# A change to a kernel

A Trainium2 kernel in raw Bass for eight cores. Each change is traced through the code before it is run; then its result is given, and at the end why.

## The inputs

From the reference program:

~~~python
D_MODEL = 2048
BATCH = 1
SEQ = 2048
DEPTH = 1
CHUNK = 64
N_META = 16
D_MIX = D_MODEL
HEAD_DIM = 64
D_ATTN = D_MIX // 2
N_HEADS = D_ATTN // HEAD_DIM
N_KV_HEADS = max(1, N_HEADS // 8)
Q_PER_KV = N_HEADS // N_KV_HEADS
D_KV = N_KV_HEADS * HEAD_DIM
WINDOW = 128
WINDOW_CHUNKS = WINDOW // CHUNK
D_POOL = D_MIX - D_ATTN
POOL_SIZES = (2, 4, 8, 16)
N_POOL_GROUPS = len(POOL_SIZES)
POOL_GROUP = D_POOL // N_POOL_GROUPS
D_IN = D_ATTN + 2 * D_KV + D_ATTN + 2 * D_POOL
ROPE_THETA = 10000.0
EPS = 1e-5
NEG = -1e30
kernel_name = "hybrid_swa_sink_pool_meta_block"
_drawn_inputs = setup_inputs
def setup_inputs(seed: int = 0) -> dict:
    key = jax.random.key(seed)
    ks = jax.random.split(key, 10)
    f32 = jnp.float32
    x = jax.random.normal(ks[0], (BATCH, SEQ, D_MODEL), f32)
    meta_tokens = jax.random.normal(ks[1], (N_META, D_MODEL), f32)
    norm_gain = 1.0 + 0.02 * jax.random.normal(ks[2], (DEPTH, D_MODEL), f32)
    w_in = jax.random.normal(ks[3], (DEPTH, D_MODEL, D_IN), f32) * D_MODEL ** -0.5
    attn_sinks = 0.5 * jax.random.normal(ks[4], (DEPTH, N_HEADS), f32)
    pool_w = jax.random.normal(ks[5], (DEPTH, N_POOL_GROUPS, POOL_GROUP, POOL_GROUP), f32) * POOL_GROUP ** -0.5
    pool_scale = 1.0 + 0.1 * jax.random.normal(ks[6], (DEPTH, D_POOL), f32)
    w_out = jax.random.normal(ks[7], (DEPTH, D_MIX, D_MODEL), f32) * D_MIX ** -0.5
    final_norm_gain = 1.0 + 0.02 * jax.random.normal(ks[8], (D_MODEL,), f32)
    return {"x": x, "meta_tokens": meta_tokens, "norm_gain": norm_gain, "w_in": w_in,
            "attn_sinks": attn_sinks, "pool_w": pool_w, "pool_scale": pool_scale,
            "w_out": w_out, "final_norm_gain": final_norm_gain}
def setup_inputs(seed=0):
    import zlib
    import numpy as np
    out = dict(_drawn_inputs(seed))
    spreads = {}
    factors = {'meta_tokens': 2.91, 'norm_gain': 5.422, 'attn_sinks': 8.0, 'final_norm_gain': 2.86}
    for name, (base, spread) in spreads.items():
        noise = np.random.default_rng([zlib.crc32(name.encode()), seed]).standard_normal(out[name].shape)
        drawn = base * np.exp(spread * noise) if base else spread * noise
        out[name] = __import__('jax').numpy.asarray(drawn.astype(out[name].dtype))
    for name, factor in factors.items():
        out[name] = (out[name] * factor).astype(out[name].dtype)
    return out
~~~

## The kernel

This version passes the check below. Parts that the changes do not touch are left out, as marked.

~~~python
from contextlib import ExitStack
import concourse.bass as bass
import numpy as np
from concourse import mybir
F32 = mybir.dt.float32
F32R = mybir.dt.float32r
ALU = mybir.AluOpType
ACT = mybir.ActivationFunctionType
AX_X = mybir.AxisListType.X
ts = bass.ts
CORES = 8
P = 128
D = 2048
KT = D // P
SEQ = 2048
TOK = SEQ // CORES
TILES = TOK // P
META = 16
CHUNK = 64
DH = 64
HALF = DH // 2
HEADS = 16
# ... lines 23 to 28 left out
D_ATTN = HEADS * DH
D_POOL = D - D_ATTN
GROUPS = 4
GROUP = D_POOL // GROUPS
HIST = 16
HALO = P
COLS = HALO + TOK
# ... lines 36 to 39 left out
BANK = 512
COL_Q, COL_K = 0, D_ATTN
COL_GA = D_ATTN + 2 * KVH * DH
# ... lines 43 to 45 left out
UNIT = 1024
Q_UNITS = KT * BANK // UNIT
KV_COLS = 2 * KVH * DH
KV_UNITS = KT * KV_COLS // UNIT
U_TILES = D_POOL // P
U_UNITS = KT * P // UNIT
# ... lines 52 to 63 stand in the diff
    s.insert(s.index(("u", 6, 1)), ("pw", 0, 0))
    s.insert(s.index(("gate", A_TILES + 3, 0)), ("pw", 1, 0))
    s += [("out", c, i) for c in range(OUTS) for i in range(Q_UNITS)]
    return s
# ... lines 68 to 74 stand in the diff
GATE_END = [AT["gate", j, U_UNITS - 1] for j in range(GATES)]
FEATURES = [(kind, j) for kind, j, i in SEQUENCE if kind in ("u", "gate") and i == 0]
FEATURE_NO = {f: m for m, f in enumerate(FEATURES)}
OUT_END = [AT["out", c, Q_UNITS - 1] for c in range(OUTS)]
HALO_STEP = 4
HALO_STEPS = KT // HALO_STEP
RAW_RING, W_RING = 3, 4
# ... lines 82 to 85 left out
def slot_of(n):
    if n < AT_OUT:
        return n % W_RING
    i = (n - AT_OUT) % LAST_SLOTS
    return (AT_OUT + i) % W_RING if i < W_RING else i
def freed_by(n):
    if n < AT_OUT + W_RING:
        return n - W_RING + 1
    if n < AT_OUT + LAST_SLOTS:
        return AT_OUT
# ... lines 96 to 101 left out
    return EARLY // EARLY_RING + n // RAW_RING - EARLY // RAW_RING
def raw_freed_by(n):
    if n < EARLY:
        return n - EARLY_RING + 1
    if n < EARLY + RAW_RING:
# ... lines 107 to 113 stand in the diff
            ahead = min(LAST_SLOTS - 1, W_RING - 1 + (n - AT_OUT) // 2)
        end = min(UNITS, n + ahead + 1)
        times.append(range(done, end))
        done = max(done, end)
# ... lines 118 to 129 stand in the diff
MIX_AT = [max(PV_AT[2 * t + 1], SCORES_AT[-1] + 8) + 1 for t in range(TILES)]
POOLED_AT = [U_END[j] + 3 for j in range(U_TILES)]
POOLED_HIGH_AT = [POOLED_AT[j] if j < 4 else max(POOLED_AT[j], PW_AT[0] + 1) for j in range(U_TILES)]
X_SUMS = KT // 2 - 1 + HALO_STEPS - 1
SUM_ORDER = (("own", 1), ("halo", 1), ("own", 2), ("own", 3), ("halo", 2), ("own", 4), ("own", 5), ("own", 6),
             ("halo", 3), ("own", 7))
H_AT = [UNITS // 4 + 4 * i for i in range(2 * TILES)]
LAST_PIECES = [(0, slice(0, BANK)), (1, slice(0, BANK // 2)), (1, slice(BANK // 2, BANK))]
LAST_BANKS = (0, 1, 4)
# ... lines 139 to 145 stand in the diff
    ctx = ExitStack()
    with ctx:
        def sb(name, shape, dt=F32, where=ctx):
            return where.enter_context(nc.sbuf_tensor(name, shape, dt))
        def sem(name):
            return ctx.enter_context(nc.semaphore(name))
        raw = sb("raw", [P, RAW_RING, UNIT])
        wh = sb("wh", [P, W_RING, UNIT], F32R)
        wl = sb("wl", [P, W_RING, UNIT], F32R)
        h = sb("h", [P, TILES, D])
        region = ExitStack()
        xw_h = sb("xw_h", [P, EXTRA, UNIT], F32R, region)
        xw_l = sb("xw_l", [P, EXTRA, UNIT], F32R, region)
        region.close()
        act = sb("act", [P, KT, 2, COLS], F32R)
        act_h, act_l = act[:, :, 0, :], act[:, :, 1, :]
        region = ExitStack()
        q_tok = sb("q_tok", [P, TILES, D_ATTN], where=region)
        before = ExitStack()
        xt = sb("xt", [P, KT, TOK], where=before)
        halo_t = sb("halo_t", [P, KT, HALO], where=before)
        before.close()
        qhl = sb("qhl", [P, TILES, HEADS // 2, 2, DH], F32R, region)
        q_t = sb("q_t", [P, TILES, 2, HEADS, CHUNK], F32R, region)
        region.close()
        mix_h = sb("mix_h", [P, KT, TOK], F32R)
        mix_l = sb("mix_l", [P, KT, TOK], F32R)
        region = ExitStack()
        sq = sb("sq", [P, 2, TOK], where=region)
        sq_sum = sb("sq_sum", [P, 2, TOK], where=region)
        halo_sum = sb("halo_sum", [P, HALO_STEP, HALO], where=region)
        ones = sb("ones", [P, 2], where=region)
        region.close()
        region = ExitStack()
        dif_h = sb("dif_h", [P, 4, TOK], F32R, region)
        dif_l = sb("dif_l", [P, 4, TOK], F32R, region)
        region.close()
        h_squares = sb("h_squares", [P, TILES, 2, BANK])
        gate = sb("gate", [P, 2, TOK])
        tanh = sb("tanh", [P, 2, TOK])
        region = ExitStack()
        kv_tok = sb("kv_tok", [P, 1 + TILES, KV_COLS], where=region)
        k_twice = sb("k_twice", [P, 1 + TILES, KVH, 2, DH], where=region)
        k_cos = sb("k_cos", [P, 1 + TILES, KVH * DH], where=region)
        k_sin = sb("k_sin", [P, 1 + TILES, KVH * DH], where=region)
# ... lines 191 to 197 stand in the diff
        fg = sb("fg", [P, D], where=region)
        region.close()
        kwin_h = sb("kwin_h", [P, WINDOWS, KVH, KEYS], F32R)
        kwin_l = sb("kwin_l", [P, WINDOWS, KVH, KEYS], F32R)
        VCOLS = (2 * KVH + 1) * DH
# ... lines 203 to 216 left out
        gain_c = sb("gain_c", [P, KT])
        pscale = sb("pscale", [P, U_TILES])
        sink_c = sb("sink_c", [P, PAIRS])
        mask = sb("mask", [P, 1])
        stat = sb("stat", [P, 2, 7, PAIRS])
        nrm = sb("nrm", [P, 2, 1 + TILES])
        fin = sb("fin", [P, TILES, PARTS + 4])
        half_c = sb("half_c", [P, 1 + TILES])
# ... lines 225 to 231 stand in the diff
        w_high, w_low, unit_done, acc_done = sem("w_high"), sem("w_low"), sem("unit_done"), sem("acc_done")
# ... lines 233 to 239 stand in the diff
            sem("q_ev_v"))
        kv_evac, k_chain, k_rot, k_tp, k_hi, k_lo = (
            sem("kv_evac"), sem("k_chain"), sem("k_rot"), sem("k_tp"), sem("k_hi"), sem("k_lo"))
        v_moved, v_hi, v_lo = sem("v_moved"), sem("v_hi"), sem("v_lo")
        f_evac, u_sum, dif_ready, dif_hi, dif_lo = (
            sem("f_evac"), sem("u_sum"), sem("dif_ready"), sem("dif_hi"), sem("dif_lo"))
        y_evac, g_halves = sem("y_evac"), sem("g_halves")
        s_done, s_chain, max_ready, exp_done, r_ready, p_norm = (
            sem("s_done"), sem("s_chain"), sem("max_ready"), sem("exp_done"), sem("r_ready"), sem("p_norm"))
        p_tp, pm_hi, pt_hi, pt_lo, pv_done, pv_evac = (
            sem("p_tp"), sem("pm_hi"), sem("pt_hi"), sem("pt_lo"), sem("pv_done"), sem("pv_evac"))
        g_tanh, g_silu, att_hi, att_lo, mix_f, mix_hi, mix_lo = (
            sem("g_tanh"), sem("g_silu"), sem("att_hi"), sem("att_lo"), sem("mix_f"), sem("mix_hi"), sem("mix_lo"))
        fg_in, h_sum, h_sq, h_gain = sem("fg_in"), sem("h_sum"), sem("h_sq"), sem("h_gain")
        f_sum, f_base, f_ms, f_r, out_a, out_v, stored = (
            sem("f_sum"), sem("f_base"), sem("f_ms"), sem("f_r"), sem("out_a"), sem("out_v"), sem("stored"))
        rstd_b = sq[:].rearrange("p s c -> p (s c)")[:, 0:COLS].rearrange("p (t c) -> p t c", c=P)
        def out_bank(c, t):
            return 2 * ((c + 1) % 2) + t
        def fin_at(t, i):
            return fin[:, t, i:i + 1]
# ... lines 261 to 266 stand in the diff
        def split_slot(n, base, extra):
            s = slot_of(n)
            return base[:, s, :] if s < W_RING else extra[:, s - W_RING, :]
        def history(j):
# ... lines 271 to 273 left out
        def v_blocks(ap):
            return ap[..., DH:VCOLS].rearrange("p w (v d) -> p w v d", v=KVH)[..., 0:DH]
        def pad_v(v, first):
            return v[:].rearrange("p (t c) d -> p t c d", c=2)[:, :, first, :]
        def meta_v(v, row):
            return v[row:row + META, DH:VCOLS].rearrange("p (v d) -> p v d", v=KVH)[:, :, 0:DH]
        def key_parts(kwin):
            by_chunk = kwin[:].rearrange("p (t c) v k -> p c v t k", c=2)
            for v in range(KVH):
                for c in range(2):
                    lo = CHUNK * (c + 1)
                    yield (by_chunk[:, c, v, :, 0:BAND],
                           ps[:, 6 + v, lo:lo + TILES * P].rearrange("p (t k) -> p t k", t=TILES))
            for v in range(KVH):
                yield kwin[:, :, v, BAND:KEYS], ps[:, 6 + v, 0:META].unsqueeze(1).broadcast_to([P, WINDOWS, META])
        block = ctx.enter_context(nc.Block())
        @block.sync
        def _(sp):
            def load(n):
# ... lines 293 to 303 stand in the diff
                    sp.dma_start(halo_t[:, ts(i, HALO_STEP), :], x_halo_t[i]).then_inc(halo_in[i], 16)
                else:
                    sp.dma_start(xt[:, 2 * i:2 * i + 2, :], x_t[i]).then_inc(x_in[i], 16)
                load(n)
            consts = [(ident[:], ident_c), (rope[:], rope_c), (mask[:], mask_c), (pscale[:], pool_scale)]
            consts += [(sink_c[CHUNK * a:CHUNK * (a + 1), :], sinks[a:a + 1, :].broadcast_to([CHUNK, PAIRS]))
                       for a in range(2)]
            for dst, src in consts:
                sp.dma_start(dst, src).then_inc(const_in, 16)
            for n in range(AT_Q1, UNITS):
                load(n)
                if n in H_AT:
                    t, half = divmod(H_AT.index(n), 2)
                    if t == 0 and half == 0:
                        sp.wait_ge(w_low, EARLY)
                    cols = ts(half, D // 2)
                    sp.dma_start(h[:, t, cols], x_own[t, :, cols]).then_inc(h_in, 16)
                if n == AT_OUT:
                    sp.wait_ge(s_done, WINDOWS)
                    sp.dma_start(fg[:], fgain.broadcast_to([P, D])).then_inc(fg_in, 16)
            for t in range(TILES):
                for i, (scaled, c) in enumerate(((out_v, 2), (out_a, 0), (out_v, 3), (out_a, 1))):
                    sp.wait_ge(scaled, 2 * t + i // 2 + 1)
                    sp.dma_start(out[ts(t, P), ts(c, BANK)], h[:, t, ts(c, BANK)]).then_inc(stored, 16)
            sp.wait_ge(stored, 16 * OUTS * TILES)
        @block.gpsimd
        def _(pool):
# ... lines 331 to 333 left out
            for done, (rows, i) in enumerate(SUM_ORDER):
                if done:
                    pool.wait_ge(x_sums, done)
                if rows == "own":
                    pool.wait_ge(x_sq_act, i + 1)
                    first = xt[:, 0:2, :] if i == 1 else sq_sum[:]
                    nc.gpsimd.tensor_tensor(sq_sum[:], first, xt[:, 2 * i:2 * i + 2, :], ALU.add).then_inc(x_sums, 1)
                else:
                    pool.wait_ge(halo_sq, i + 1)
                    first = halo_t[:, 0:HALO_STEP, :] if i == 1 else halo_sum[:]
                    nc.gpsimd.tensor_tensor(halo_sum[:], first, halo_t[:, ts(i, HALO_STEP), :], ALU.add
                                            ).then_inc(x_sums, 1)
# ... lines 346 to 348 left out
            pool.wait_ge(x_ms, 1)
            nc.gpsimd.tensor_tensor(nrm[:, 1, :], nrm[:, 0, :], half_c[:], ALU.pow).then_inc(rstd_ready, 1)
            pool.wait_ge(rstd_ready, 1)
# ... lines 352 to 366 left out
            def divide(c):
                pool.wait_ge(r_ready, c + 1)
                for v in range(KVH):
                    js = slice(PPK * v, PPK * (v + 1))
                    nc.gpsimd.tensor_tensor(
                        prob[:, js, :], prob[:, js, :],
                        stat[:, c % 2, 5, js].unsqueeze(2).broadcast_to([P, PPK, KEYS]), ALU.mult).then_inc(p_norm, 1)
# ... lines 374 to 381 left out
            for c in range(OUTS - 1):
                for t in range(TILES):
                    pool.wait_ge(h_sq, TILES * c + t + 1)
                    nc.gpsimd.tensor_tensor(h[:, t, ts(c, BANK)], h[:, t, ts(c, BANK)], fg[:, ts(c, BANK)], ALU.mult
# ... lines 386 to 391 left out
        def _(act):
            def copy(dst, src, scale=1.0):
                return nc.scalar.activation(dst, src, ACT.Copy, scale=scale)
            def split(n):
# ... lines 396 to 399 left out
                if kind == "kv":
                    halo_high(i)
                act.wait_ge(raw_in[raw_slot(n)], 16 * (raw_use(n) + (raw_slot(n) >= FIRST)))
                if n >= W_RING:
# ... lines 404 to 410 stand in the diff
                copy(act_h[:, k, HALO:COLS], xt[:, k, :], gain_c[:, k:k + 1]).then_inc(x_hi, 1)
            def halo_high(g):
                act.wait_ge(halo_in[g], 16)
                for k in range(HALO_STEP * g, HALO_STEP * (g + 1)):
                    copy(act_h[:, k, 0:HALO], halo_t[:, k, :], gain_c[:, k:k + 1]).then_inc(halo_hi, 1)
            def halo_squares(g):
                act.wait_ge(halo_lo, HALO_STEP * (g + 1))
                here = halo_t[:, ts(g, HALO_STEP), :]
                nc.scalar.activation(here, here, ACT.Square).then_inc(halo_sq, 1)
            def squares(i):
                act.wait_ge(x_lo, 2 * i + 2)
                here = xt[:, 2 * i:2 * i + 2, :]
                nc.scalar.activation(here, here, ACT.Square).then_inc(x_sq_act, 1)
            def group_done(n, t, earlier):
                if t < TILES - 1:
                    act.wait_ge(acc_done, earlier + 1)
                else:
                    act.wait_ge(unit_done, n + 1)
            def queries(g):
                for t in range(TILES):
                    group_done(AT["q", g, Q_UNITS - 1], t, 0 if g == 0 else 3)
                    copy(q_tok[:, t, ts(g, BANK)], ps[:, Q_BANKS[g][t], :]).then_inc(q_evac, 1)
            def queries_high(g):
# ... lines 434 to 441 stand in the diff
                    copy(q_t[:, t, :, 8 * g:8 * g + 4, :].rearrange("p x h c -> p h x c"),
                         ps[:, 2 + 2 * t, :].rearrange("p (h x c) -> p h x c", h=4, x=2)).then_inc(q_ev_a, 1)
            def keys_values():
                act.wait_ge(rstd_ready, 1)
                for t in range(1 + TILES):
                    if t < TILES:
                        act.wait_ge(acc_done, 2 + t)
                    else:
                        act.wait_ge(unit_done, AT_Q1)
                    copy(kv_tok[:, t, :], ps[:, 2 + t, 0:KV_COLS], nrm[:, 1, t:t + 1]).then_inc(kv_evac, 1)
            def values():
                act.wait_ge(kv_evac, 1 + TILES)
                v_tok = kv_tok[:, :, KVH * DH:KV_COLS]
                copy(v_raw[0:CHUNK, :, :], v_tok[CHUNK:P, 0:TILES, :]).then_inc(v_moved, 1)
                copy(v_raw[CHUNK:P, :, :], v_tok[0:CHUNK, 1:1 + TILES, :]).then_inc(v_moved, 1)
            def values_high():
                act.wait_ge(zeroed, 7)
                act.wait_ge(v_moved, 2)
                v_tok = kv_tok[:, :, KVH * DH:KV_COLS]
                copy(v_blocks(pad_v(v_h, 0)), v_raw[:].rearrange("p t (v d) -> p t v d", v=KVH)).then_inc(v_hi, 1)
                copy(v_blocks(pad_v(v_h, 1)), v_tok[:, 1:1 + TILES, :].rearrange("p t (v d) -> p t v d", v=KVH)
                     ).then_inc(v_hi, 1)
                for r in (0, 32):
                    copy(meta_v(vm, r), heads(v_tok[0:META, 0, :], KVH)).then_inc(v_hi, 1)
# ... lines 466 to 470 left out
            def pooled_high(j):
                act.wait_ge(dif_ready, j + 1)
                if j >= 4:
                    act.wait_ge(unit_done, PW_AT[0] + 1)
                copy(dif_h[:, j % 4, :], dif[:, j % 2, :]).then_inc(dif_hi, 1)
            def pooled_out(w):
                act.wait_ge(unit_done, PW_AT[w] + 1)
# ... lines 478 to 490 left out
            def probs_high(c, v):
# ... lines 492 to 495 left out
                copy(pm[0:META, :], ps[0:META, 6, :]).then_inc(pm_hi, 1)
                copy(p_h[:], ps[:, 5, :]).then_inc(pt_hi, 1)
                act.wait_ge(pm_hi, 2 * n + 1)
                copy(pm[64:64 + META, :], pm[0:META, :].bitcast(F32)).then_inc(pm_hi, 1)
# ... lines 500 to 505 left out
            def attention_high(t):
                act.wait_ge(s_done, WINDOWS)
                act.wait_ge(pv_evac, 2 * (t + 1))
                copy(mix_h[:, 0:PAIRS, ts(t, P)], mixed[:, 0:PAIRS, ts(t, P)]).then_inc(att_hi, 1)
            def pool_mix_high(j):
                act.wait_ge(s_done, WINDOWS)
                act.wait_ge(mix_f, j - A_TILES + 1)
                copy(mix_h[:, j, :], mixed[:, j, :]).then_inc(mix_hi, 1)
            def sum_squares(c, t):
                act.wait_ge(h_sum, TILES * c + t + 1)
                if c > 0:
                    act.wait_ge(h_sq, TILES * (c - 1) + t + 1)
                nc.scalar.activation(h_squares[:, t, 0, :], h[:, t, ts(c, BANK)], ACT.Square, accum_out=fin[:, t, c:c + 1]
                                     ).then_inc(h_sq, 1)
            act.dma_start(gain_c[:], gain).then_inc(gain_in, 16)
# ... lines 521 to 532 stand in the diff
                for m in SPLITS_AT[n]:
                    split(m)
                if n in HALO_SQUARES_AT:
                    halo_squares(HALO_SQUARES_AT.index(n))
                if n in SQUARES_AT:
                    squares(SQUARES_AT.index(n))
                if n == AT["q", 0, Q_UNITS - 1] + 1:
                    queries(0)
                    act.wait_ge(const_in, 16 * N_CONST)
                    copy(ident_r[:], ident[:]).then_inc(ident_ready, 1)
                if n == RSTD_AT + 1:
                    keys_values()
                    values()
                if n == RSTD_ROW_AT + 1:
                    act.wait_ge(rstd_tp, 1)
                    copy(rstd_row[:], ps[:, 6, P + U0:P + COLS]).then_inc(rstd_ev, 1)
                if n == RSTD_AT + 2:
                    values_high()
                if n == RSTD_AT + 4:
# ... lines 552 to 583 left out
            for i, (t, cols) in enumerate(LAST_PIECES):
# ... lines 585 to 594 left out
                for c in range(OUTS // 2):
                    copy(h[:, t, ts(c, BANK)], h[:, t, ts(c, BANK)], fin_at(t, F_RSTD)).then_inc(out_a, 1)
        @block.vector
        def _(dve):
            tt, tsc, stt = nc.vector.tensor_tensor, nc.vector.tensor_scalar, nc.vector.scalar_tensor_tensor
            def split(n):
# ... lines 601 to 606 left out
                dve.wait_ge(w_high, n + 1)
                tt(split_slot(n, wl, xw_l), raw_buf(n), split_slot(n, wh, xw_h).bitcast(F32), ALU.subtract
                   ).then_inc(w_low, 1)
            def input_low(k):
                dve.wait_ge(x_hi, k + 1)
                stt(act_l[:, k, HALO:COLS], xt[:, k, :], gain_c[:, k:k + 1], act_h[:, k, HALO:COLS].bitcast(F32), ALU.mult,
                    ALU.subtract).then_inc(x_lo, 1)
            def halo_low(g):
                for k in range(HALO_STEP * g, HALO_STEP * (g + 1)):
                    dve.wait_ge(halo_hi, k + 1)
                    stt(act_l[:, k, 0:HALO], halo_t[:, k, :], gain_c[:, k:k + 1], act_h[:, k, 0:HALO].bitcast(F32),
                        ALU.mult, ALU.subtract).then_inc(halo_lo, 1)
            def mean_squares():
# ... lines 620 to 639 stand in the diff
                dve.wait_ge(q_chain, 3 * g + 2)
                tt(q4, q4, table(0, 16), ALU.mult).then_inc(q_chain, 1)
# ... lines 642 to 650 stand in the diff
                    nc.vector.tensor_copy(q_t[:, t, :, 8 * g + 4:8 * g + 8, :].rearrange("p x h c -> p h x c"),
                                          ps[:, 3 + 2 * t, :].rearrange("p (h x c) -> p h x c", h=4, x=2)
                                          ).then_inc(q_ev_v, 1)
            def rotate_keys():
                dve.wait_ge(kv_evac, 1 + TILES)
                n = 1 + TILES
                k = kv_tok[:, :, 0:KVH * DH]
                k5 = k.rearrange("p t (v s d) -> p t v s d", v=KVH, s=2)
                r5 = k_sin[:].rearrange("p t (v s d) -> p t v s d", v=KVH, s=2)
                def table(i, m):
                    return rope[:, :, ts(i, HALF)].unsqueeze(2).broadcast_to([P, n, m, HALF])
                tt(k_cos[:].rearrange("p t (g d) -> p t g d", d=HALF), k.rearrange("p t (g d) -> p t g d", d=HALF),
                   table(0, 2 * KVH), ALU.mult).then_inc(k_chain, 1)
                tt(r5[:, :, :, 0, :], k5[:, :, :, 1, :], table(1, KVH), ALU.mult).then_inc(k_chain, 1)
                tt(r5[:, :, :, 1, :], k5[:, :, :, 0, :], table(2, KVH), ALU.mult).then_inc(k_chain, 1)
                dve.wait_ge(k_chain, 3)
                for s in range(2):
                    last = tt(k_twice[:, :, :, s, :], k_cos[:].rearrange("p t (v d) -> p t v d", v=KVH),
                              k_sin[:].rearrange("p t (v d) -> p t v d", v=KVH), ALU.add)
                last.then_inc(k_rot, 1)
            def values_low():
                dve.wait_ge(v_hi, 4)
                v_tok = kv_tok[:, :, KVH * DH:KV_COLS]
                tt(v_blocks(pad_v(v_l, 0)), v_raw[:].rearrange("p t (v d) -> p t v d", v=KVH),
                   v_blocks(pad_v(v_h, 0)).bitcast(F32), ALU.subtract)
                tt(v_blocks(pad_v(v_l, 1)), v_tok[:, 1:1 + TILES, :].rearrange("p t (v d) -> p t v d", v=KVH),
                   v_blocks(pad_v(v_h, 1)).bitcast(F32), ALU.subtract).then_inc(v_lo, 1)
                tt(meta_v(vm, 64), heads(v_tok[0:META, 0, :], KVH), meta_v(vm, 0).bitcast(F32), ALU.subtract
                   ).then_inc(v_lo, 1)
            def keys_low():
                dve.wait_ge(k_hi, 1)
                for (dst, src), (high, _) in zip(key_parts(kwin_l), key_parts(kwin_h)):
                    last = tt(dst, src, high.bitcast(F32), ALU.subtract)
                last.then_inc(k_lo, 1)
            def feature_evac(m):
# ... lines 686 to 691 stand in the diff
                if kind == "u" and j >= 2:
                    dve.wait_ge(dif_ready, j - 1)
                if kind == "u":
                    lo = HIST - history(j)
                    tt(u_buf[:, j % 2, lo:UCOLS], ps[:, m % 2, 0:UCOLS - lo], rstd_row[:, lo:UCOLS], ALU.mult
                       ).then_inc(f_evac, 1)
                else:
                    dst = mixed[:, j, :] if j < A_TILES else gate[:, j % 2, :]
                    nc.vector.tensor_reduce(dst, ps[:, m % 2, :].rearrange("p (s c) -> p c s", s=2), AX_X, ALU.add
                                            ).then_inc(g_halves, 1)
                    dve.wait_ge(g_halves, j + 1)
                    tt(dst, dst, rstd_row[:, HIST:UCOLS], ALU.mult).then_inc(f_evac, 1)
            def pooled(j):
# ... lines 705 to 708 left out
                stt(dif[:, j % 2, :], (s_a, s_b)[(steps - 1) % 2][:, HIST:UCOLS], 1.0 / (1 << steps),
                    u_buf[:, j % 2, HIST:UCOLS], ALU.mult, ALU.subtract).then_inc(dif_ready, 1)
# ... lines 711 to 714 left out
            def maxima(c):
# ... lines 716 to 730 left out
                stt(st[:, 6, :], st[:, 0, :], DH ** -0.5, sink_c[:], ALU.mult, ALU.max).then_inc(s_chain, 1)
                dve.wait_ge(s_chain, n + 2)
                tt(st[:, 3, :], sink_c[:], st[:, 6, :], ALU.subtract)
                tsc(st[:, 1, :], st[:, 6, :], -1.0, None, ALU.mult).then_inc(max_ready, 1)
            def sums(c):
                st = stat[:, c % 2]
                dve.wait_ge(exp_done, c + 1)
                tt(st[:, 2, :], st[:, 2, :], st[:, 4, :], ALU.add).then_inc(s_chain, 1)
                dve.wait_ge(s_chain, 3 * (c + 1) + 1)
                nc.vector.reciprocal(st[:, 5, :], st[:, 2, :]).then_inc(r_ready, 1)
            def probs_low(c, v):
# ... lines 742 to 745 left out
                tt(p_l[:], ps[:, 5, :], p_h[:].bitcast(F32), ALU.subtract).then_inc(pt_lo, 1)
            def silu(j):
                dve.wait_ge(g_tanh, j + 1)
                g = mixed[:, j, :] if j < A_TILES else gate[:, j % 2, :]
                stt(g, tanh[:, j % 2, :], 1.0, g, ALU.add, ALU.mult).then_inc(g_silu, 1)
                if j >= A_TILES:
# ... lines 752 to 754 left out
                    stt(m, m, 0.5, g, ALU.mult, ALU.mult).then_inc(mix_f, 1)
            def pool_mix_low(j):
                dve.wait_ge(mix_hi, j - A_TILES + 1)
                tt(mix_l[:, j, :], mixed[:, j, :], mix_h[:, j, :].bitcast(F32), ALU.subtract).then_inc(mix_lo, 1)
            def attended(c):
                dve.wait_ge(pv_done, KVH * (c + 1))
                dve.wait_ge(g_silu, A_TILES)
                m = mixed[:, 0:PAIRS, ts(c, CHUNK)]
                stt(m, heads(ps[:, 7, :], PAIRS), 0.5, m, ALU.mult, ALU.mult).then_inc(pv_evac, 1)
            def attention_low(t):
                dve.wait_ge(att_hi, t + 1)
                tt(mix_l[:, 0:PAIRS, ts(t, P)], mixed[:, 0:PAIRS, ts(t, P)], mix_h[:, 0:PAIRS, ts(t, P)].bitcast(F32),
                   ALU.subtract).then_inc(att_lo, 1)
            def residual(c, t):
                if t < TILES - 1:
                    dve.wait_ge(acc_done, 5 + c)
                else:
                    dve.wait_ge(unit_done, OUT_END[c] + 1)
                dve.wait_ge(h_in, 16 * 2 * TILES)
# ... lines 774 to 786 stand in the diff
                        maxima(c)
                for m, (kind, j) in enumerate(FEATURES):
                    if n == AT[kind, j, U_UNITS - 1] + 1:
                        feature_evac(m)
                if n == RSTD_AT + 1:
# ... lines 792 to 800 stand in the diff
                    values_low()
                if n == RSTD_AT + 5:
# ... lines 803 to 810 stand in the diff
                    if n == Q_AT[g] + 1:
                        queries_t(g)
                for j in range(U_TILES):
                    if n == POOLED_AT[j]:
# ... lines 815 to 838 left out
            for i, (t, cols) in enumerate(LAST_PIECES):
# ... lines 840 to 842 left out
                else:
                    dve.wait_ge(unit_done, UNITS)
                mine = h[:, t, ts(c, BANK)][:, cols]
                tt(mine, ps[:, LAST_BANKS[i], cols], mine, ALU.add).then_inc(h_sum, 1)
# ... lines 847 to 853 left out
                tsc(fin_at(t, F_BASE), fin_at(t, F_SUM), 1.0 / D, EPS, ALU.mult, ALU.add).then_inc(f_base, 1)
                dve.wait_ge(f_base, t + 1)
                dve.wait_ge(h_sq, m + 1)
                stt(fin_at(t, F_MS), fin_at(t, n), 1.0 / D, fin_at(t, F_BASE), ALU.mult, ALU.add).then_inc(f_ms, 1)
# ... lines 858 to 860 left out
                third, last = ts(OUTS - 2, BANK), ts(OUTS - 1, BANK)
                tsc(h[:, t, third], h[:, t, third], r, None, ALU.mult).then_inc(out_v, 1)
                stt(h[:, t, last], h[:, t, last], r, fg[:, last], ALU.mult, ALU.mult).then_inc(out_v, 1)
        @block.tensor
        def _(pe):
            mm, tp = nc.tensor.matmul, nc.tensor.transpose
            def parts(out_ap, x_h, x_l, y_h, y_l, first, last):
                mm(out_ap, x_l, y_h, start=first, stop=False)
                mm(out_ap, x_h, y_h, start=False, stop=False)
                return mm(out_ap, x_h, y_l, start=False, stop=last)
            def unit(n, cols):
                return (split_slot(n, wh, xw_h).rearrange("p (k n) -> p k n", n=cols),
                        split_slot(n, wl, xw_l).rearrange("p (k n) -> p k n", n=cols))
            def token_tile(n, i, cols, bank, x_h, x_l, part=slice(None)):
                u_h, u_l = unit(n, cols)
                kn = UNIT // cols
                for kk in range(kn):
                    k = kn * i + kk
# ... lines 879 to 885 stand in the diff
                        free(t)
                    last = token_tile(n, i, cols, bank, lambda k: x_h(k, t), lambda k: x_l(k, t))
                    if t == len(banks) - 1:
                        last.then_inc(unit_done, 1)
                    elif (i + 1) * UNIT == KT * cols:
                        last.then_inc(acc_done, 1)
            def own(a):
                return lambda k, t: a[:, k, HALO + P * t:HALO + P * (t + 1)]
            def every(a):
                return lambda k, t: a[:, k, ts(t, P)]
# ... lines 896 to 916 stand in the diff
                return mm(ps[:, bank, 0:TOK], w_l, act_h[:, k, HALO:COLS], start=False, stop=k == KT - 1)
            def feature_unit(n, kind, j, i):
                m = FEATURE_NO[kind, j]
                pe.wait_ge(w_low, n + 1)
# ... lines 921 to 924 left out
                cols = slice(HALO - history(j), COLS)
                u_h, u_l = unit(n, P)
                kn = UNIT // P
                for kk in range(kn):
                    k = kn * i + kk
                    if kind == "gate":
                        last = gate_parts(m % 2, k, u_h[:, kk, :], u_l[:, kk, :])
                        continue
                    last = parts(ps[:, m % 2, 0:COLS - cols.start], u_h[:, kk, :], u_l[:, kk, :], act_h[:, k, cols],
                                 act_l[:, k, cols], k == 0, k == KT - 1)
                last.then_inc(unit_done, 1)
            def sums_of_squares():
                pe.wait_ge(zeroed, 3)
                pe.wait_ge(x_sums, X_SUMS)
                for s in range(HALO_STEP):
                    mm(ps[:, 6, 0:2], halo_sum[:, s, :], ones[:, 0:2], start=s == 0, stop=s == HALO_STEP - 1)
                for t in range(TILES):
                    for s in range(2):
                        last = mm(ps[:, 6, ts(1 + t, 2)], sq_sum[:, s, ts(t, P)], ones[:, 0:2], start=s == 0, stop=s == 1)
                last.then_inc(x_sums, 1)
            def pool_products(w):
                n = PW_AT[w]
                pe.wait_ge(w_low, n + 1)
                pe.wait_ge(dif_lo, 4 * (w + 1))
                pe.wait_ge(exp_done, sum(a < n for a in SCORES_AT))
                u_h, u_l = unit(n, GROUP)
                for j in range(4):
                    g, f = divmod(j, 2)
                    for k in range(2):
                        last = parts(ps[:, 2 + g, ts(f, TOK)], u_h[:, 2 * g + k, ts(f, P)], u_l[:, 2 * g + k, ts(f, P)],
# ... lines 955 to 961 stand in the diff
                    pe.wait_ge(q_evac, 2 * TILES)
                else:
                    pe.wait_ge(q_ev_a, TILES)
                    pe.wait_ge(q_ev_v, TILES)
                for t in range(TILES):
                    for hh in range(8):
                        last = tp(ps[:, 2 + 2 * t + hh // 4, ts(hh % 4, P)].bitcast(F32R),
                                  qhl[:, t, hh, :, :].rearrange("p s d -> p (s d)"), ident_r[:])
                    last.then_inc(q_tp, 1)
            def keys():
# ... lines 972 to 975 left out
                for v in range(KVH):
                    for t in range(1 + TILES):
                        last = tp(ps[:, 6 + v, ts(t, P)], k_twice[:, t, v, :, :].rearrange("p s d -> p (s d)"), ident[:])
# ... lines 979 to 1004 left out
            def attend(c, v):
# ... lines 1006 to 1008 left out
                if n == 0:
                    pe.wait_ge(v_lo, 2)
# ... lines 1011 to 1013 left out
                for a in range(2):
                    lo = 2 * DH * v + DH * (1 - a)
                    cols = slice(lo, lo + 2 * DH)
                    def half(p, rows=P):
# ... lines 1018 to 1055 left out
            for n, (kind, a, i) in enumerate(SEQUENCE[:OUT_END[OUTS - 2] + 1]):
# ... lines 1057 to 1062 left out
                elif kind == "kv":
                    pe.wait_ge(halo_lo, UNIT // KV_COLS * (i + 1))
# ... lines 1065 to 1069 left out
                else:
# ... lines 1071 to 1075 left out
                    banks = [out_bank(a, t) for t in range(TILES)]
# ... lines 1077 to 1079 left out
            for p, (t, cols) in enumerate(LAST_PIECES):
                out_free(c, t)
                for i in range(Q_UNITS):
                    n = AT["out", c, i]
                    if p == 0:
                        pe.wait_ge(w_low, n + 1)
                    last = token_tile(n, i, BANK, LAST_BANKS[p], lambda k: mix_h[:, k, ts(t, P)],
                                      lambda k: mix_l[:, k, ts(t, P)], cols)
                    if p == len(LAST_PIECES) - 1:
                        last.then_inc(unit_done, 1)
                if p < len(LAST_PIECES) - 1:
                    last.then_inc(acc_done, 1)
def _rope_tables():
    inv = (1.0 / (np.float32(10000.0) ** (np.arange(HALF, dtype=np.float32) * np.float32(2.0 / DH)))).astype(np.float32)
    tables = []
    for core in range(CORES):
        own = META + TOK * core + np.arange(TOK)
        before = np.maximum(own[0] - CHUNK + np.arange(CHUNK), 0)
# ... lines 1098 to 1123 left out
def kernel(x, meta_tokens, norm_gain, w_in, attn_sinks, pool_w, pool_scale, w_out, final_norm_gain):
# ... lines 1125 to 1137 left out
    for core in range(CORES):
        fill = [meta] * ((HALO - META - CHUNK) // META)
        before = [xs[TOK * core - CHUNK:TOK * core]] if core else [meta] * (CHUNK // META)
        halo = np.concatenate([meta, *fill, *before])
        own = xs[TOK * core:TOK * (core + 1)]
# ... lines 1143 to 1158 left out
~~~

## The check

Each version is built for the chip and then run in the instruction-level simulator with its race detector on. The run must end, and the outputs must be finite and agree with the reference within bounds. A version can fail by a data race, a semaphore race, a deadlock, NaN or inf, wrong values, a read of memory that it has not written, or a refusal by the build. The simulator fills memory that was never written with NaN and refuses most reads of bytes that still belong to an earlier tile. The race detector takes semaphore waits and drains, with what follows from them, as order. Queue order serves between TensorE's matmuls and transposes, except in the row-tile case below; on another engine it does not order a compute instruction's write after an earlier compute instruction's read, whatever the distance. It also counts as data races, when nothing orders them, two engines on one PSUM bank and 32-partition quadrant, reads included; two matmuls from different row tiles of one tiling mode into one bank and quadrant; and two Pool instructions in which different Q7 cores both read or both write the same 16 partitions, the cores being counted from each operand's start partition. A wait on an engine's compute instruction covers its earlier compute instructions. Most reads of SBUF or PSUM bytes last written under another tensor's name are refused, padding included.

## Change 1, to the kernel above

~~~diff
--- before.py
+++ after.py
@@ -52,12 +52,14 @@
 A_TILES = D_ATTN // P
 GATES = D // P
 OUTS = D // BANK
+PAIRED = 2
+FIRST = 2 * PAIRED
 def _sequence():
     s = []
     for i in range(KV_UNITS):
         s += [("q", 0, 2 * i), ("q", 0, 2 * i + 1), ("kv", 0, i)]
-    s.insert(1, ("q", 1, 0))
-    s += [("q", 1, i) for i in range(1, Q_UNITS)]
+    s[:2] = [("q", g, i) for i in range(PAIRED) for g in range(2)]
+    s += [("q", 1, i) for i in range(PAIRED, Q_UNITS)]
     s += [("gate", j, i) for j in range(A_TILES) for i in range(U_UNITS)]
     s += [("u", j, i) for j in range(U_TILES) for i in range(U_UNITS)]
     s += [("gate", j, i) for j in range(A_TILES, GATES) for i in range(U_UNITS)]
@@ -68,7 +70,7 @@
 SEQUENCE = _sequence()
 UNITS = len(SEQUENCE)
 AT = {u: n for n, u in enumerate(SEQUENCE)}
-AT_Q1, AT_OUT = AT["q", 1, 1], AT["out", 0, 0]
+AT_Q1, AT_OUT = AT["q", 1, PAIRED], AT["out", 0, 0]
 Q_BANKS = ((0, 1), (5, 7))
 PW_AT = [AT["pw", w, 0] for w in range(2)]
 U_END = [AT["u", j, U_UNITS - 1] for j in range(U_TILES)]
@@ -107,7 +109,7 @@
         return EARLY - EARLY_RING + raw_slot(n) + 1
     return n - RAW_RING + 1
 def _split_times():
-    times, done = [], 2
+    times, done = [], FIRST
     for n in range(UNITS):
         ahead = W_RING - 1
         if n >= AT_OUT:
@@ -118,12 +120,14 @@
     return times
 SPLITS_AT = _split_times()
 HALO_SQUARES_AT = [AT["kv", 0, g] + 1 for g in range(HALO_STEPS)]
-SQUARES_AT = [7 + i for i in range(KT // 2)]
+SQUARES_AT = [6 + i for i in range(KT // 2)]
+ROTATE_AT = (AT["q", 0, Q_UNITS - 1] + 2, AT["q", 1, Q_UNITS - 1] + 1)
 RSTD_AT = AT_Q1 + 2
 RSTD_ROW_AT = AT_Q1 + 4
-K_AT = AT_Q1 + 11
-Q_AT = (AT_Q1 + 9, AT_Q1 + 15)
+K_AT = AT_Q1 + 9
+Q_AT = (AT_Q1 + 8, AT_Q1 + 13)
 SCORES_AT = (30, 36, 44, 53)
+HIGH_FIRST = 10
 PROBS_AT = {(c, v): SCORES_AT[c] + 5 + 3 * v for c in range(WINDOWS) for v in range(KVH)}
 ATTEND_AT = {(c, v): SCORES_AT[c] + 8 + 3 * v for c in range(WINDOWS) for v in range(KVH)}
 PV_AT = [max(ATTEND_AT[c, KVH - 1], GATE_END[A_TILES - 1] + 2) + 1 for c in range(WINDOWS)]
@@ -139,7 +143,6 @@
 LAST_PIECE = [max(i for i, (s, _) in enumerate(LAST_PIECES) if s == t) for t in range(TILES)]
 PARTS = OUTS + 1
 F_SUM, F_BASE, F_MS, F_RSTD = range(PARTS, PARTS + 4)
-FIRST = 2
 WARM_UP = 4
 N_CONST = 6
 def build(nc, x_t, x_halo_t, x_own, weights, gain, sinks, pool_scale, fgain, rope_c, ident_c, mask_c, out):
@@ -191,7 +194,6 @@
         q_sin = sb("q_sin", [P, TILES, BANK], where=region)
         v_raw = sb("v_raw", [P, TILES, KVH * DH], where=region)
         rope = sb("rope", [P, 1 + TILES, 3 * HALF], where=region)
-        rope_q = sb("rope_q", [P, TILES, 3 * HALF], where=region)
         region.close()
         mixed = sb("mixed", [P, KT, TOK])
         region = ExitStack()
@@ -225,7 +227,7 @@
         ps = ctx.enter_context(nc.psum_tensor("ps", [P, 8, BANK], F32))
         gain_in, const_in, zeroed, ident_ready, h_in = (
             sem("gain_in"), sem("const_in"), sem("zeroed"), sem("ident_ready"), sem("h_in"))
-        x_first = [sem(f"x_first{k}") for k in range(2)]
+        x_first = [sem(f"x_first{k}") for k in range(FIRST)]
         w_first = [sem(f"w_first{k}") for k in range(2 * FIRST)]
         x_in = [sem(f"x_in{i}") for i in range(KT // 2)]
         raw_in = [sem(f"raw_in{i}") for i in range(EARLY_RING)]
@@ -233,7 +235,7 @@
         halo_in = [sem(f"halo_in{g}") for g in range(HALO_STEPS)]
         halo_hi, halo_lo, halo_sq = sem("halo_hi"), sem("halo_lo"), sem("halo_sq")
         half_high, half_low, x_hi, x_lo = sem("half_high"), sem("half_low"), sem("x_hi"), sem("x_lo")
-        x_sums, x_ms, rstd_ready, rope_scaled = sem("x_sums"), sem("x_ms"), sem("rstd_ready"), sem("rope_scaled")
+        x_sums, x_ms, rstd_ready = sem("x_sums"), sem("x_ms"), sem("rstd_ready")
         x_sq_act, rstd_wide, rstd_tp, rstd_ev = sem("x_sq_act"), sem("rstd_wide"), sem("rstd_tp"), sem("rstd_ev")
         q_evac, q_chain, q_rot, q_hi, q_lo, q_tp, q_ev_a, q_ev_v = (
             sem("q_evac"), sem("q_chain"), sem("q_rot"), sem("q_hi"), sem("q_lo"), sem("q_tp"), sem("q_ev_a"),
@@ -261,6 +263,8 @@
         def heads(ap, n):
             return ap.rearrange("p (h d) -> p h d", h=n)
         early_raw = h[:].rearrange("p t (s c) -> p (t s) c", c=UNIT)
+        def first_unit(k, g):
+            return 2 * (k // 2) + g
         def raw_buf(n):
             i = raw_slot(n)
             return raw[:, i, :] if i < RAW_RING else early_raw[:, i - RAW_RING, :]
@@ -293,11 +297,11 @@
                 if n >= EARLY_RING:
                     sp.wait_ge(w_low, raw_freed_by(n))
                 sp.dma_start(raw_buf(n), weights[n]).then_inc(raw_in[raw_slot(n)], 16)
-            for k in range(2):
-                sp.dma_start(xt[:, k, :], x_t[0, :, k, :]).then_inc(x_first[k], 16)
-                for n in range(FIRST):
-                    sp.dma_start(raw_buf(n)[:, ts(k, BANK)], weights[n, :, ts(k, BANK)]
-                                 ).then_inc(w_first[FIRST * k + n], 16)
+            for k in range(FIRST):
+                sp.dma_start(xt[:, k, :], x_t[k // 2, :, k % 2, :]).then_inc(x_first[k], 16)
+                for g in range(2):
+                    n, cols = first_unit(k, g), ts(k % 2, BANK)
+                    sp.dma_start(raw_buf(n)[:, cols], weights[n, :, cols]).then_inc(w_first[2 * k + g], 16)
             for n in range(FIRST, AT_Q1):
                 kind, _, i = SEQUENCE[n]
                 if kind == "kv":
@@ -404,7 +408,7 @@
                     act.wait_ge(unit_done, freed_by(n))
                 copy(split_slot(n, wh, xw_h), raw_buf(n)).then_inc(w_high, 1)
             def input_high(k):
-                if k < 2:
+                if k < FIRST:
                     act.wait_ge(x_first[k], 16)
                 else:
                     act.wait_ge(x_in[k // 2], 16)
@@ -434,8 +438,10 @@
                 act.wait_ge(q_rot, g + 1)
                 if g > 0:
                     act.wait_ge(q_tp, TILES * g)
-                copy(qhl[:, :, :, 0, :], q_tok[:, :, ts(g, BANK)].rearrange("p t (h d) -> p t h d", d=DH)
-                     ).then_inc(q_hi, 1)
+                act.wait_ge(rstd_ready, 1)
+                for t in range(TILES):
+                    copy(qhl[:, t, :, 0, :], q_tok[:, t, ts(g, BANK)].rearrange("p (h d) -> p h d", d=DH),
+                         nrm[:, 1, 1 + t:2 + t]).then_inc(q_hi, 1)
             def queries_t(g):
                 for t in range(TILES):
                     act.wait_ge(q_tp, TILES * g + t + 1)
@@ -521,12 +527,12 @@
             act.wait_ge(zeroed, 1)
             nc.scalar.activation(fin[:, 0, 0:1], half_c[:, 0:1], ACT.Exp)
             act.wait_ge(gain_in, 16)
-            for k in range(2):
+            for k in range(FIRST):
                 input_high(k)
-                for n in range(FIRST):
-                    act.wait_ge(w_first[FIRST * k + n], 16)
-                    cols = ts(k, BANK)
-                    copy(wh[:, n, cols], raw_buf(n)[:, cols]).then_inc((half_high, w_high)[k], 1)
+                for g in range(2):
+                    act.wait_ge(w_first[2 * k + g], 16)
+                    n, cols = first_unit(k, g), ts(k % 2, BANK)
+                    copy(wh[:, n, cols], raw_buf(n)[:, cols]).then_inc((half_high, w_high)[k % 2], 1)
             for n in range(UNITS):
                 if n == AT["q", 1, Q_UNITS - 1] + 1:
                     queries(1)
@@ -620,20 +626,16 @@
                 dve.wait_ge(x_sums, X_SUMS + 1)
                 tsc(nrm[:, 0, :], ps[:, 6, 0:2 * (1 + TILES)].rearrange("p (t s) -> p t s", s=2)[:, :, 0], 1.0 / D, EPS,
                     ALU.mult, ALU.add).then_inc(x_ms, 1)
-            def scale_rope():
+            def rotate_queries(g):
                 dve.wait_ge(const_in, 16 * N_CONST)
-                dve.wait_ge(rstd_ready, 1)
-                for t in range(TILES):
-                    tsc(rope_q[:, t, :], rope[:, 1 + t, :], nrm[:, 1, 1 + t:2 + t], None, ALU.mult
-                        ).then_inc(rope_scaled, 1)
-            def rotate_queries(g):
-                dve.wait_ge(rope_scaled, TILES)
                 dve.wait_ge(q_evac, TILES * (g + 1))
+                if g > 0:
+                    dve.wait_ge(q_rot, g)
                 q = q_tok[:, :, ts(g, BANK)]
                 q5 = q.rearrange("p t (h s d) -> p t h s d", s=2, d=HALF)
                 r5 = q_sin[:].rearrange("p t (h s d) -> p t h s d", s=2, d=HALF)
                 def table(i, n):
-                    return rope_q[:, :, ts(i, HALF)].unsqueeze(2).broadcast_to([P, TILES, n, HALF])
+                    return rope[:, 1:1 + TILES, ts(i, HALF)].unsqueeze(2).broadcast_to([P, TILES, n, HALF])
                 tt(r5[:, :, :, 0, :], q5[:, :, :, 1, :], table(1, 8), ALU.mult).then_inc(q_chain, 1)
                 tt(r5[:, :, :, 1, :], q5[:, :, :, 0, :], table(2, 8), ALU.mult).then_inc(q_chain, 1)
                 q4 = q.rearrange("p t (g d) -> p t g d", d=HALF)
@@ -642,9 +644,11 @@
                 dve.wait_ge(q_chain, 3 * g + 3)
                 tt(q, q, q_sin[:], ALU.add).then_inc(q_rot, 1)
             def queries_low(g):
-                dve.wait_ge(q_hi, g + 1)
-                tt(qhl[:, :, :, 1, :], q_tok[:, :, ts(g, BANK)].rearrange("p t (h d) -> p t h d", d=DH),
-                   qhl[:, :, :, 0, :].bitcast(F32), ALU.subtract).then_inc(q_lo, 1)
+                for t in range(TILES):
+                    dve.wait_ge(q_hi, TILES * g + t + 1)
+                    stt(qhl[:, t, :, 1, :], q_tok[:, t, ts(g, BANK)].rearrange("p (h d) -> p h d", d=DH),
+                        nrm[:, 1, 1 + t:2 + t], qhl[:, t, :, 0, :].bitcast(F32), ALU.mult, ALU.subtract
+                        ).then_inc(q_lo, 1)
             def queries_t(g):
                 for t in range(TILES):
                     dve.wait_ge(q_tp, TILES * g + t + 1)
@@ -686,6 +690,7 @@
                 kind, j = FEATURES[m]
                 if m == 0:
                     dve.wait_ge(rstd_ev, 1)
+                    dve.wait_ge(v_lo, 2)
                 dve.wait_ge(unit_done, AT[kind, j, U_UNITS - 1] + 1)
                 if kind == "gate" and j >= A_TILES + 2:
                     dve.wait_ge(mix_f, j - A_TILES - 1)
@@ -774,13 +779,13 @@
                 cols = h[:, t, ts(c, BANK)]
                 tt(cols, ps[:, out_bank(c, t), :], cols, ALU.add).then_inc(h_sum, 1)
             dve.wait_ge(gain_in, 16)
-            for k in range(2):
+            for k in range(FIRST):
                 input_low(k)
-                for n in range(FIRST):
-                    dve.wait_ge((half_high, w_high)[k], n + 1)
-                    cols = ts(k, BANK)
+                for g in range(2):
+                    n, cols = first_unit(k, g), ts(k % 2, BANK)
+                    dve.wait_ge((half_high, w_high)[k % 2], n + 1)
                     tt(wl[:, n, cols], raw_buf(n)[:, cols], wh[:, n, cols].bitcast(F32), ALU.subtract
-                       ).then_inc((half_low, w_low)[k], 1)
+                       ).then_inc((half_low, w_low)[k % 2], 1)
             for n in range(UNITS):
                 for c in range(WINDOWS):
                     if n == SCORES_AT[c] + 1:
@@ -792,9 +797,9 @@
                     mean_squares()
                 for m in SPLITS_AT[n]:
                     split(m)
-                if n == RSTD_AT + 2:
-                    scale_rope()
-                    rotate_queries(0)
+                for g in range(2):
+                    if n == ROTATE_AT[g]:
+                        rotate_queries(g)
                 if n == RSTD_AT + 3:
                     rotate_keys()
                 if n == RSTD_AT + 4:
@@ -803,8 +808,6 @@
                     queries_low(0)
                 if n == K_AT + 1:
                     keys_low()
-                if n == AT["q", 1, Q_UNITS - 1] + 1:
-                    rotate_queries(1)
                 if n == Q_AT[1] - 1:
                     queries_low(1)
                 for g in range(2):
@@ -879,7 +882,24 @@
                     last = parts(ps[:, bank, 0:cols][:, part], x_h(k), x_l(k), u_h[:, kk, part], u_l[:, kk, part], k == 0,
                                  k == KT - 1)
                 return last
+            def early_unit(n, i, cols, banks, x_h, x_l):
+                u_h, u_l = unit(n, cols)
+                kn = UNIT // cols
+                pe.wait_ge(w_high, n + 1)
+                for t, bank in enumerate(banks):
+                    for kk in range(kn):
+                        k, o = kn * i + kk, ps[:, bank, 0:cols]
+                        mm(o, x_h(k, t), u_h[:, kk, :], start=k == 0, stop=False)
+                        mm(o, x_l(k, t), u_h[:, kk, :], start=False, stop=False)
+                pe.wait_ge(w_low, n + 1)
+                for t, bank in enumerate(banks):
+                    for kk in range(kn):
+                        last = mm(ps[:, bank, 0:cols], x_h(kn * i + kk, t), u_l[:, kk, :], start=False, stop=False)
+                last.then_inc(unit_done, 1)
             def token_unit(n, i, cols, banks, x_h, x_l, free):
+                if n < HIGH_FIRST:
+                    early_unit(n, i, cols, banks, x_h, x_l)
+                    return
                 pe.wait_ge(w_low, n + 1)
                 for t, bank in enumerate(banks):
                     if i == 0:
@@ -896,21 +916,23 @@
             def mixes(a):
                 return lambda k, t: a[:, k, ts(t, P)]
             def first_units():
-                for k in range(2):
-                    for n in range(FIRST):
+                for k in range(FIRST):
+                    half = k % 2
+                    for g in range(2):
+                        n = first_unit(k, g)
                         u_h, u_l = unit(n, BANK)
-                        outs = [(ps[:, bank, :], t) for t, bank in enumerate(Q_BANKS[n])]
+                        outs = [(ps[:, bank, :], t) for t, bank in enumerate(Q_BANKS[g])]
                         pe.wait_ge(x_hi, k + 1)
-                        pe.wait_ge((half_high, w_high)[k], n + 1)
+                        pe.wait_ge((half_high, w_high)[half], n + 1)
                         for o, t in outs:
-                            mm(o, own(act_h)(k, t), u_h[:, k, :], start=k == 0, stop=False)
+                            mm(o, own(act_h)(k, t), u_h[:, half, :], start=k == 0, stop=False)
                         pe.wait_ge(x_lo, k + 1)
                         for o, t in outs:
-                            mm(o, own(act_l)(k, t), u_h[:, k, :], start=False, stop=False)
-                        pe.wait_ge((half_low, w_low)[k], n + 1)
+                            mm(o, own(act_l)(k, t), u_h[:, half, :], start=False, stop=False)
+                        pe.wait_ge((half_low, w_low)[half], n + 1)
                         for o, t in outs:
-                            last = mm(o, own(act_h)(k, t), u_l[:, k, :], start=False, stop=False)
-                        if k == 1:
+                            last = mm(o, own(act_h)(k, t), u_l[:, half, :], start=False, stop=False)
+                        if half == 1:
                             last.then_inc(unit_done, 1)
             def gate_parts(bank, k, w_h, w_l):
                 mm(ps[:, bank, :], w_h, act[:, k, :, HALO:COLS], start=k == 0, stop=False)
@@ -955,7 +977,7 @@
                                      dif_h[:, 2 * g + k, :], dif_l[:, 2 * g + k, :], k == 0, k == 1)
                 last.then_inc(unit_done, 1)
             def queries(g):
-                pe.wait_ge(q_lo, g + 1)
+                pe.wait_ge(q_lo, TILES * (g + 1))
                 pe.wait_ge(ident_ready, 1)
                 if g == 0:
                     pe.wait_ge(kv_evac, 1 + TILES)
~~~

### Trace

1. Hunks in order.
 - Constants and `_sequence`: PAIRED=2, FIRST=4, new unit order.
 - AT_Q1 becomes AT["q",1,2].
 - `_split_times`: starts at FIRST.
 - Schedule: SQUARES_AT, ROTATE_AT, K_AT, Q_AT, HIGH_FIRST.
 - The old FIRST=2 and the tensor `rope_q` go.
 - Semaphores: four x_first, eight w_first; rope_scaled goes.
 - `first_unit` is added, and SP loads four x slices and eight weight halves.
 - Act: `input_high` bound, `queries_high` per tile with scale nrm, start loop of four.
 - DVE: `scale_rope` goes, `rotate_queries` reads `rope`, `queries_low` uses a scalar operand, a v_lo wait is added in `feature_evac`, start loop and ROTATE_AT dispatch change.
 - PE: `early_unit`, `first_units` of four, q_lo count.

2. Sequence. KVH=2, KV_COLS=256, KV_UNITS=4, Q_UNITS=8. The list becomes q00, q10, q01, q11, kv0 (4), q02, q03, kv1 (7), q04, q05, kv2 (10), q06, q07 (12), kv3 (13), q12 to q17 (14 to 19), gates from 20. AT_Q1=14. `first_unit(k, g)` gives 0,1 / 0,1 / 2,3 / 2,3, so unit 2i+g is q g i, as the list has it.

3. SP start. k=3 loads xt[:,3,:] from x_t[1,:,1,:] and the second halves of units 2 and 3; w_first index 2k+g ends at 7 of eight. The loop from 4 to 13 meets kv0..3 and q0 2..7, so halo 0..3 and x_in 2..7; x pairs 0 and 1 came through x_first. `input_high` with `k < FIRST` waits on the matching semaphore.

4. Does the raw ring count still fit? raw has 3 slots and early_raw 4, seven early slots. The Act wait is `16 * (raw_use(n) + (raw_slot(n) >= FIRST))`. Unit 4 uses slot 4: 0+1 gives 16, one load. Unit 7 uses slot 0: 1+0 gives 16, its first load on raw_in. Unit 10 uses slot 3: 16, likewise. The body of `raw_use` is partly left out; its printed late formula agrees with slot use counts for EARLY a multiple of 21, and slot 2's count drops by one exactly as its first load moved to w_first. Reuse of slot 3 by unit 10 waits w_low 4, met by k=3, n=3.

5. Half semaphores. half_high rises 1,2 at k=0 and 3,4 at k=2; w_high 1,2 at k=1 and 3,4 at k=3. Waits use n+1, with n=0,1 then 2,3. half_low and w_low follow alike. Each has one incrementing engine, so no ambiguous wait appears.

6. PE start. `start=k == 0` opens banks 0,1 (g=0) and 5,7 (g=1) once; k=1..3 accumulate. unit_done goes 1,2 at k=1 and 3,4 at k=3. `_split_times` gives an empty range at n=0 and unit 4 at n=1; unit 4's slot 0 is freed by unit_done 1. No loop of waits.

7. `early_unit` serves n=4..9. Does a missing acc_done break a count? The last q0 and kv units are 12 and 13, beyond HIGH_FIRST=10, so acc_done is 1 from q0, 2 and 3 from kv, 4 from q1; `queries(1)` waits 4, `keys_values` 2 and 3 and unit_done 14. kv0 starts banks 2,3,4 at k=0; kn=4. It reads wh after w_high n+1 and wl after w_low n+1, and unit_done sits on the last matmul, after which slots are reused. kv needs halo_lo, printed in the loop: `pe.wait_ge(halo_lo, UNIT // KV_COLS * (i + 1))`. The x wait for q units and the `free` passed for kv are left out, as are the lines choosing n below FIRST; nothing is concluded from them.

8. Squares. `squares(7)` at n=13 needs x_lo 16; k=14,15 belong to q07, unit 12, split at n=9. Halo squares at 5, 8, 11, 14 follow halo_low at splits 1, 4, 7, 10. Squaring overwrites xt only after x_lo, so after DVE has read it. Pool's sums wait on x_sq_act and halo_sq; no circular wait.

9. Rotation 0 at DVE n=14 needs q_evac 2, from Act n=13, which needs unit_done 13; unit 12 was split at n=9. const_in comes after load(13), which waits only for w_low 7. Rotation 1 at n=20 needs q_evac 4; Act makes it at the top of its n=20. q_sin is reused after `dve.wait_ge(q_rot, g)`. The in-place product waits q_chain 3g+2, the add 3g+3. rope[:, 1:3, ...] gives the same tables as rope_q before scaling, and nrm enters later; rotation is linear, so the values agree.

10. `queries_high`: Copy with a [P,1] scale, a form keys_values already has. `queries_low` computes q*nrm minus high in one scalar_tensor_tensor. q_hi reaches 2 then 4, waits are TILES*g+t+1; q_lo waits are 2 and 4. All operands are SBUF and start at partition 0. DVE's nrm read is ordered through q_hi, since Act waited for rstd_ready.

11. Overlay suspicion: qhl and q_t lie over xt and halo_t. q_rot formerly carried rstd_ready through rope_scaled; does Pool's read of xt now race with Act's write of qhl? `act.wait_ge(rstd_ready, 1)` closes it: rstd_ready follows x_ms, which follows PE's sums, which wait `x_sums` X_SUMS. For g=1 the q_tp wait covers PE's reads. q_tok itself is below xt and does not overlap it.

12. Overlay of `mixed` on the kv region. In words: kv_tok 0–767, k_twice to 1535, k_cos to 1919, k_sin to 2303, q_sin to 3327, v_raw to 3583, rope to 3871. mixed has 4096, so dropping rope_q shifts nothing after it. Gate 0 writes words 0–255 at DVE n=22. Rotation 1 now precedes values_low at n=20, so its q_chain waits do not cover that read of kv_tok, and queue order does not protect a write after a read. The new `dve.wait_ge(v_lo, 2)` does: both v_lo increments cover values_low and, earlier on DVE, rotate_keys. Act's kv_tok reads precede v_hi 4, on which values_low waited.

13. Gate 3 writes over k_twice at DVE n=28; keys_low at 24 waited k_hi. Act's keys_high body, which should tie that to PE's k_tp, is left out and untouched. k_cos and k_sin were last read in rotate_keys. q_sin and rope fall under tiles 9 to 15, written in the pool stage after PW waits.

14. Banks and shifted times. PE `queries(0)` at 22 writes banks 2..5 after kv_evac 3 and q_evac 4, so bank 5 is free. Keys at 23 use banks 6 and 7; 7 was evacuated by that same q_evac 4. Bank 6 holds rstd_tp results read by Act at n=19; the keys' own waits are left out. `queries(1)` at 27 waits q_ev_a and q_ev_v 2, before scores at 30. queries_low(0) at 21 and queries_low(1) at 26 each precede PE's use by one; Act's dispatch of queries_high is left out.

15. The x_first and w_first additions are six semaphores, less one removed. The Trainium skill's overview gives 256 per NeuronCore, and the printed list is well below that.

16. No fault was met. The riskiest access is gate 0's write over kv_tok, closed by `dve.wait_ge(v_lo, 2)`; next is qhl over xt, closed by the rstd_ready wait. What remains is in left-out PE and Act dispatch lines. The forecast is a pass.

Verdict before the run: it passes the check (chance of passing: 85 in 100).

### Result

The version passed the check.

## Why change 1 passed

A near version failed with a data race:

~~~text
RaceCondition: Single-core race (core 0)
WRITE(mixed) without proper synchronization with prior op READ(kv_tok) which is DVE instruction #77, but this WRITE is only synchronized with DVE instructions through #73.
Prior Instruction I-1240 : DVE TensorTensor out=[dt.float32r@vm_set+20544:[[320, 16], [128, 2], [1, 64]]] in=[dt.float32@kv_tok_set+128:[[768, 16], [1, 128]], dt.float32@vm_set+64:[[320, 16], [128, 2], [1, 64]]] op=AluOpType.subtract  update:S[v_lo]++1
[cut]
~~~

From that version to this one:

~~~diff
--- before.py
+++ after.py
@@ -691,4 +691,5 @@
                 if m == 0:
                     dve.wait_ge(rstd_ev, 1)
+                    dve.wait_ge(v_lo, 2)
                 dve.wait_ge(unit_done, AT[kind, j, U_UNITS - 1] + 1)
                 if kind == "gate" and j >= A_TILES + 2:
~~~

The easiest place to break was the overlay of `mixed` on the tensors of the K/V stage. Feature 0 is a gate with j = 0, and `feature_evac` writes its reduction into `mixed[:, j, :]`, which covers bytes of `kv_tok`. `values_low` reads `kv_tok` through `v_tok` on the same engine, DVE.

The check's own rule decides: on an engine other than TensorE, queue order does not order a write after an earlier read. A wait must cover that read.

Before the change, `rotate_queries(1)` came later in the DVE loop, at `AT["q", 1, Q_UNITS - 1] + 1`, below `values_low`. Its `q_chain` waits, on DVE instructions issued after `values_low`, covered the read. `ROTATE_AT` keeps the same n = 20 for g = 1, but `values_low`, at `RSTD_AT + 4`, moves with `AT_Q1` from n = 19 to n = 20, and the call of the rotation now stands above it in the loop body, so those waits come too early.

The added `dve.wait_ge(v_lo, 2)` takes their place: the second `v_lo` increment is on the last `tt` of `values_low`, and a wait on an engine's compute instruction covers its earlier compute instructions. The near version lacks only that line. Its message names the write of `mixed` against the `kv_tok` read of DVE instruction #77, which updates `v_lo`, with DVE synchronized only through #73.

On a chip. No chip run of this version is shown, and a pass in the simulator leaves that open.

The trace in hindsight. The forecast was right. Step 12 decided it: it found the earlier place of rotation 1, the write of gate 0 over `kv_tok`, and the closing wait. The near version's message confirms the race of the `mixed` write with the `kv_tok` read, and the one-line repair confirms the wait; the place of rotation 1 is read from the code.

Step 4's remark on the late formula holds: the count starts from zero, and with rings of 7 and 3, EARLY = 21 gives 3 + 7 - 7 = 3 at n = 21 in slot 0, after three early uses. EARLY = 14 would not agree, since it gives 2 + 5 - 4 = 3 at n = 15 in slot 0, after only two.

Steps 4, 7, 13 and 14 leaned partly on left-out bodies or dispatch lines; the run settles those doubts for the check.

To carry over. When a block of same-engine instructions moves earlier in a kernel with overlaid tensors, list which earlier reads its waits used to cover, and check that a later write to the overlaid bytes still has a wait that covers them.
